# A change to a kernel

A Trainium2 kernel in raw Bass. Each change is traced through the code before it is run; then its result is given, and at the end why.

## The inputs

From the reference program:

~~~python
D_MODEL = 1024
BATCH = 1
SEQ = 512
DEPTH = 2
EXPAND = 2
E_WIDTH = EXPAND * D_MODEL
CONV_W = 3
CHUNK = 128
SG_HEADS = 8
SG_HEAD_DIM = E_WIDTH // SG_HEADS
N_MIXERS = 2
N_A = (DEPTH + 1) // 2
N_B = DEPTH // 2
EPS = 1e-6
kernel_name = "hybrid_shortconv_gmlp_adaln_encoder"
_drawn_inputs = setup_inputs
def setup_inputs(seed: int = 0) -> dict:
    key = jax.random.key(seed)
    ks = jax.random.split(key, 16)
    f32 = jnp.float32
    D, E = D_MODEL, E_WIDTH
    x = jax.random.normal(ks[0], (BATCH, SEQ, D), f32)
    c = jax.random.normal(ks[1], (BATCH, D), f32)
    norm_g = 1.0 + 0.05 * jax.random.normal(ks[2], (DEPTH, D), f32)
    w_mod = 0.2 * D ** -0.5 * jax.random.normal(ks[3], (DEPTH, D, 3 * D), f32)
    b_mod = 0.02 * jax.random.normal(ks[4], (DEPTH, 3 * D), f32)
    a_w_in = D ** -0.5 * jax.random.normal(ks[5], (N_A, D, 4 * E), f32)
    a_w_conv = CONV_W ** -0.5 * jax.random.normal(ks[6], (N_A, E, CONV_W), f32)
    a_w_out = E ** -0.5 * jax.random.normal(ks[7], (N_A, E, D), f32)
    b_w_in = D ** -0.5 * jax.random.normal(ks[8], (N_B, D, 3 * E), f32)
    b_ln_g = 1.0 + 0.05 * jax.random.normal(ks[9], (N_B, E), f32)
    b_ln_b = 0.02 * jax.random.normal(ks[10], (N_B, E), f32)
    b_w_s = CHUNK ** -0.5 * jax.random.normal(ks[11], (N_B, SG_HEADS, CHUNK, CHUNK), f32)
    b_b_s = 1.0 + 0.1 * jax.random.normal(ks[12], (N_B, SG_HEADS, CHUNK), f32)
    b_w_out = E ** -0.5 * jax.random.normal(ks[13], (N_B, E, D), f32)
    final_g = 1.0 + 0.05 * jax.random.normal(ks[14], (D,), f32)
    return {"x": x, "c": c, "norm_g": norm_g, "w_mod": w_mod, "b_mod": b_mod,
            "a_w_in": a_w_in, "a_w_conv": a_w_conv, "a_w_out": a_w_out,
            "b_w_in": b_w_in, "b_ln_g": b_ln_g, "b_ln_b": b_ln_b,
            "b_w_s": b_w_s, "b_b_s": b_b_s, "b_w_out": b_w_out,
            "final_g": final_g}
def setup_inputs(seed=0):
    import zlib
    import numpy as np
    out = dict(_drawn_inputs(seed))
    spreads = {}
    factors = {'norm_g': 5.288, 'b_mod': 3.064, 'b_ln_g': 45.952, 'b_ln_b': 189.746, 'b_b_s': 23.921}
    for name, (base, spread) in spreads.items():
        noise = np.random.default_rng([zlib.crc32(name.encode()), seed]).standard_normal(out[name].shape)
        drawn = base * np.exp(spread * noise) if base else spread * noise
        out[name] = __import__('jax').numpy.asarray(drawn.astype(out[name].dtype))
    for name, factor in factors.items():
        out[name] = (out[name] * factor).astype(out[name].dtype)
    return out
~~~

## The kernel

This version passes the check below. Parts that the changes do not touch are left out, as marked.

~~~python
from contextlib import ExitStack
import numpy as np
import concourse.bass as bass
from concourse import mybir
F32 = mybir.dt.float32
F32R = mybir.dt.float32r
ACT = mybir.ActivationFunctionType
ALU = mybir.AluOpType
P = 128
D = 1024
S = 512
E = 2048
KD = D // P
KE = E // P
NCH = S // P
HALF = S // 2
# ... lines 17 to 24 left out
FREE = 2
# ... lines 26 to 29 left out
OFF = 6
PAIRS = KE // 2
DPAIRS = KD // 2
W_AOUT = 8
# ... lines 34 to 49 left out
WIDE = 120
WIDE_AT = 32
# ... lines 52 to 60 left out
B_1, B_2, B_11 = 0, 2048, 3072
# ... lines 62 to 67 left out
N_W = 3584
# ... lines 69 to 93 left out
C_CONV = C_FG + KD
N_COL = C_CONV + 3 * KE
def build(nc, stream, xt, cols_d, wst_d, bs_d, out):
    ctx = ExitStack()
    with ctx:
        def sb(name, shape, dt=F32):
            return ctx.enter_context(nc.sbuf_tensor(name, shape, dt))
        def sem(name):
            return ctx.enter_context(nc.semaphore(name))
        base = (nc.sbuf_base + 31) // 32 * 32
        sb("arena", [P, 204 * 256])
        def at_kb(name, kb, shape, dt=F32):
            return nc.alloc_sbuf_tensor_at(name, shape, dt, offset=base + 1024 * kb)
        x_s = at_kb("x_s", 0, [P, KD, S])
        w_hi_s = at_kb("w_hi_s", 24, [P, RING, SLOT], F32R)
        w_lo_s = at_kb("w_lo_s", 40, [P, RING, SLOT], F32R)
        x_sq = at_kb("x_sq", 124, [P, KD, S])
        hf = at_kb("hf", 140, [P, KD, S])
        acc_s = at_kb("acc_s", 198, [P, 2, S])
        raw_s = at_kb("raw_s", 92, [P, S_RING, SLOT])
        silu_w = at_kb("silu_w", 188, [P, KD, WIDE])
# ... lines 115 to 122 stand in the diff
        zs = at_kb("zs", 188, [P, 2, S])
        pc = at_kb("pc", 192, [P, 2, 3, HALF])
        acc_a = at_kb("acc_a", 56, [P, 4, HALF])
        acc_b = at_kb("acc_b", 198, [P, 6, HALF])
        w_hi = at_kb("w_hi", 0, [P, RING, SLOT], F32R)
        w_lo = at_kb("w_lo", 16, [P, RING, SLOT], F32R)
        x = at_kb("x", 32, [P, KD, S])
        ws = at_kb("ws", 172, [P, 8, P])
        vn = at_kb("vn", 28, [P, 2, S])
        wh_b = [at_kb(f"wh_b{g}", (32, 0)[g], [P, N_W], F32R) for g in range(2)]
        wl_b = [at_kb(f"wl_b{g}", (46, 14)[g], [P, N_W], F32R) for g in range(2)]
        wt_b = [at_kb(f"wt_b{g}", (46, 14)[g], [P, 2048]) for g in range(2)]
        pc_b = at_kb("pc_b", 198, [P, 2, 3, HALF])
        x_b = at_kb("x_b", 0, [P, KD, S])
        w_hi_b = at_kb("w_hi_b", 28, [P, RING, SLOT], F32R)
        w_lo_b = at_kb("w_lo_b", 44, [P, RING, SLOT], F32R)
        y_hi = at_kb("y_hi", 92, [P, KE, S], F32R)
        y_lo = at_kb("y_lo", 124, [P, KE, S], F32R)
        raw_l = at_kb("raw_l", 60, [P, 4, SLOT])
# ... lines 142 to 149 stand in the diff
        ssum = at_kb("ssum", 196, [P, S])
        cols = sb("cols", [P, N_COL])
        silu_c = sb("silu_c", [P, KD])
        mod = sb("mod", [P, 6 * KD])
        amp = sb("amp", [P, 2 * KD])
        variance = sb("variance", [P, NCH])
        rstd = sb("rstd", [P, NCH])
# ... lines 157 to 162 stand in the diff
        ones = sb("ones", [P, P])
        def fold_src(groups):
            k = ACC_AT[groups[0]]
            return acc_b[:, k:k + len(groups), :] if k < 6 else acc_a[:, k - 6:k - 6 + len(groups), :]
        def fold_dst(groups):
            n = FOLD_AT[groups[0]]
            return tmp[:, 0:2, :].rearrange("p a (k e) -> p (a k) e", e=P)[:, n:n + len(groups), :]
# ... lines 170 to 172 left out
        pp = [ctx.enter_context(nc.psum_tensor(f"pp{b}", [P, S], F32)) for b in range(4)]
        p_aux = ctx.enter_context(nc.psum_tensor("p_aux", [P, 4, S], F32))
        p_small, p_rstd = p_aux[:, 0, :], p_aux[:, 1, :]
        p_pair = [p_aux[:, 2 + u, :] for u in range(2)]
        x_kept = nc.dram_tensor("x_kept", (P, KD, S), F32, kind="Internal").ap()
        x_of = [x, x_b]
        bank_a_b, bank_b_b, bank_c_b = [p_pair[0], p_pair[1]], [pp[2], pp[0]], [pp[3], pp[1]]
# ... lines 180 to 203 left out
        cg_ready, xh_used, sz_ready, bg_used = sem("cg_ready"), sem("xh_used"), sem("sz_ready"), sem("bg_used")
        y_cut = sem("y_cut")
        x_updated = sem("x_updated")
        v_gelu = sem("v_gelu")
        u_done = sem("u_done")
        vn_cut, sv_done, sv_used = sem("vn_cut"), sem("sv_done"), sem("sv_used")
        z_done_b, y_made_b, x_out, x_back = sem("z_done_b"), sem("y_made_b"), sem("x_out"), [sem(f"x_back{k}") for k in range(4)]
# ... lines 211 to 216 stand in the diff
        dve_step = sem("dve_step")
        s_sum, s_hi_cut, s_cut = sem("s_sum"), sem("s_hi_cut"), sem("s_cut")
        neg, lo_begun = sem("neg"), sem("lo_begun")
        b11_hi, b11_cut, b2_in = sem("b11_hi"), sem("b11_cut"), [sem(f"b2_in{par}") for par in range(2)]
        t_sum, t_hi_cut, t_cut = sem("t_sum"), sem("t_hi_cut"), sem("t_cut")
        prod, copied, c_sum = sem("prod"), sem("copied"), sem("c_sum")
# ... lines 223 to 247 left out
        halves = [slice(0, HALF), slice(HALF, S)]
# ... lines 249 to 260 left out
        def of_b(i, g, each, more):
            return 2 * each * i + (each * g + more)
# ... lines 263 to 275 left out
        def _(sp):
# ... lines 277 to 410 left out
            for n in range(DPAIRS):
                sp.wait_ge(out_ready, 2 * n + 2)
                sp.dma_start(out[:, 2 * n:2 * n + 2, halves[0]], x_b[:, 2 * n:2 * n + 2, halves[0]]).then_inc(out_sent, 16)
            for k in range(0, KD, 2):
                sp.wait_ge(out_ready, KD + k + 1)
                sp.dma_start(out[:, k, halves[1]], x_b[:, k, halves[1]]).then_inc(out_sent, 16)
            sp.wait_ge(out_sent, 16 * (DPAIRS + KD))
        @block.gpsimd
        def _(pool):
# ... lines 420 to 432 left out
            def low_b(i, g):
                pool.wait_ge(neg_b, of_b(i, g, 1, 1))
                pool.sem_inc(lo_begun_b, 1)
                pool.dma_start(wl_b[g][:, B_2:B_11].bitcast(F32), raw[:, 2 * g + 1, :],
                               accum_op=ALU.add).then_inc(b2_in_b[g], 16)
            for k in range(N_RSQRT):
# ... lines 439 to 441 left out
                n = NCH if k in (0, 3) else 2
                pool.tensor_tensor(rstd[:, 0:n], variance[:, 0:n], minus_half[:, 0:n], ALU.pow).then_inc(power_ready, 1)
                if k == 0:
                    for n, w in enumerate(BY_DMA):
                        slot = w_at(w)[0]
                        pool.wait_ge(neg_w, n + 1)
                        pool.dma_start(w_lo_s[:, w % 4, :].bitcast(F32), raw[:, slot, :],
                                       accum_op=ALU.add).then_inc(w_lo_in[slot], 16)
                    with pool.Fori(1, PAIRS) as i:
                        for g in range(4):
                            par = g % 2
                            pool.wait_ge(neg, of_pair(i, g, 1, 1))
                            pool.sem_inc(lo_begun, 1)
                            pool.dma_start(wl[par][:, B_2:B_11].bitcast(F32), raw[:, 2 * par + 1, :],
                                           accum_op=ALU.add).then_inc(b2_in[par], 16)
# ... lines 457 to 462 left out
                    pool.wait_ge(sv_used, 2 + KE)
                if k in (0, 3):
                    pool.wait_ge(stat_sum, 1 if k == 0 else 3)
                    pool.memset(ssum[:, :], 0.0).then_inc(sq_added, 1)
        @block.scalar
        def _(act):
# ... lines 469 to 475 stand in the diff
                    act.wait_ge(blocks, 2 * w - (2 * AHEAD - FREE))
                act.activation(to[:, slot[0], :], raw[:, slot[1], :], ACT.Copy).then_inc(hi_cut, 1)
            def cut_hi_start(w):
                slot, land = w_at(w)
                cut_hi(w, (w % 4, slot), land, first=w <= AHEAD, to=w_hi_s)
                if w in BY_DMA:
                    act.activation(w_lo_s[:, w % 4, :], raw[:, slot, :], ACT.Copy, scale=-1.0).then_inc(neg_w, 1)
            def cut_hi_late(n, s, layer=0):
                w = s + AHEAD
                if layer or not isinstance(n, int) or 4 * n + w < W_BUZ:
                    cut_hi(4 * n + w, (w % 4, w % 4), 16 * (n + 15 + w // 4 + layer * UZ_SLOTS // 4), to=(w_hi, w_hi_b)[layer])
            def h_tiles(layer, done, tiles, at):
                for k in tiles:
                    act.wait_ge(h_scaled, done + k + 1)
                    if not layer:
                        for to, by in ((h_hi[:, k, at], h_hi_cut), (hf[:, k, at], h_made)):
                            act.activation(to, hf[:, k, at], ACT.Identity, scale=amp[:, k:k + 1],
                                           bias=mod[:, k:k + 1]).then_inc(by, 1)
                        continue
                    act.activation(staged(layer, k, at), staged(layer, k, at), ACT.Identity,
                                   scale=amp[:, KD * layer + k:KD * layer + k + 1],
                                   bias=mod[:, 3 * KD * layer + k:3 * KD * layer + k + 1]).then_inc(h_made, 1)
                    act.wait_ge(h_made, done + k + 1)
                    act.activation(h_hi[:, k, at], staged(layer, k, at), ACT.Copy).then_inc(h_hi_cut, 1)
# ... lines 500 to 505 left out
            for kp, before, after in ((0, [0], [2]), (1, [1], []), (2, [3, 5], [4, 6]), (3, [7], [])):
                if kp == 0:
# ... lines 508 to 510 left out
                    for st in range(2):
                        ins = act.activation(work[:, 0, P * st:P * (st + 1)], ident[:, :], ACT.Copy,
                                             scale=rstd[:, st:st + 1])
# ... lines 514 to 522 left out
            def whole(i, g):
                par = g % 2
                r = raw[:, 2 * par, :].rearrange("p (k u e) -> p k u e", u=2, e=P)
                return r[:, :, 0, :], wh[par][:, B_11:N_W].rearrange("p (k e) -> p k e", e=P)
            def cut_b11(i, g, first=False):
                b11, hi = whole(i, g)
                act.wait_ge(landed[2 * (g % 2)], of_slot(i, g, W_ROUNDS))
                if first:
                    act.wait_ge(blocks, FREE + (10, 16)[g])
                else:
                    act.wait_ge(prod, made(i, g - 2, "Q1"))
                act.activation(hi, b11, ACT.Copy).then_inc(b11_hi, 1)
            def hi_b2(i, g, first=False):
                par = g % 2
                act.wait_ge(landed[2 * par + 1], of_slot(i, g, W_ROUNDS))
# ... lines 538 to 540 left out
            def neg_b2(i, g):
                par = g % 2
                act.activation(wl[par][:, B_2:B_11], raw[:, 2 * par + 1, :], ACT.Copy, scale=-1.0).then_inc(neg, 1)
# ... lines 544 to 557 left out
            def conv_centre(i, u):
# ... lines 559 to 561 left out
                act.activation(work[:, u, :], tmp[:, 2 + u, :], ACT.Copy,
                               scale=cols[:, bass.ds(2 * i + (C_CONV + KE + u), 1)]).then_inc(conv_mid, 1)
# ... lines 564 to 576 left out
            for u in range(2):
                act.wait_ge(xh_used, u + 1)
                act.activation(work[:, u, :], tmp[:, 2 + u, :], ACT.Copy,
                               scale=cols[:, C_CONV + KE + u:C_CONV + KE + u + 1]).then_inc(conv_first, 1)
# ... lines 581 to 640 left out
            last = PAIRS - 1
# ... lines 642 to 660 left out
            def fold_move(layer, j, s):
# ... lines 662 to 664 left out
                src, dst = fold_src(groups), fold_dst(groups)
# ... lines 666 to 674 left out
            def square_x(layer, j):
                for u in range(2):
                    act.wait_ge(x_updated, 2 * j + (X_STEPS * layer + FREE + u + 2))
# ... lines 678 to 680 left out
            def square_half(layer, half):
                for u in range(2):
                    act.wait_ge(x_updated, X_STEPS * layer + FREE + 1 + 6 + 2 * half + u + 1)
# ... lines 684 to 693 left out
            for n in range(2):
                act.activation(rs_bc[:, n * S:(n + 1) * S], p_pair[n][:, :], ACT.Copy).then_inc(sv_used, 1)
            last = W_AOUT // 4 + DPAIRS - 1
# ... lines 697 to 710 left out
            def v_gelus(c, sts, wait):
                for st in sts:
                    act.wait_ge(*wait(st))
                    part = y32[:, 4 * c:4 * c + 4, P * st:P * (st + 1)] if isinstance(c, int) else \
                        y32[:, bass.ds(4 * c, 4), P * st:P * (st + 1)]
                    act.activation(part, v_bank(st)[:, :].rearrange("p (m e) -> p m e", e=P), ACT.Gelu).then_inc(v_gelu, 1)
# ... lines 717 to 721 left out
            def hi_s_b(n):
                act.wait_ge(s_sum_b, (1, 2, 4, 3)[n])
                act.activation(s_hi[:, n, :, :], s_f[:, n, :, :], ACT.Copy).then_inc(s_hi_cut_b, 1)
            def free_b(i, g, name):
                if not isinstance(i, int) or i:
                    act.wait_ge(prod_b, made_b(i - 1, g, name))
                elif g:
                    act.wait_ge(blocks, FREE + 2 * W_BUZ)
                else:
                    act.wait_ge(x_out, 64)
            def cut_b11_b(i, g):
# ... lines 733 to 735 left out
                act.activation(wh_b[g][:, B_11:N_W].rearrange("p (k e) -> p k e", e=P), r[:, :, 0, :],
                               ACT.Copy).then_inc(b11_hi_b, 1)
            def hi_b2_b(i, g):
                act.wait_ge(landed[2 * g + 1], landed_b(i))
                free_b(i, g, "Q3")
                act.activation(wh_b[g][:, B_2:B_11], raw[:, 2 * g + 1, :], ACT.Copy)
            def neg_b2_b(g):
                act.activation(wl_b[g][:, B_2:B_11], raw[:, 2 * g + 1, :], ACT.Copy, scale=-1.0).then_inc(neg_b, 1)
            def hi_t_b(i, g, n):
                act.wait_ge(t_sum_b, of_b(i, g, 3, (1, 3)[n]))
                free_b(i, g, "Q4")
                at = slice(1024 * n, 1024 * (n + 1))
                act.activation(wh_b[g][:, at], wt_b[g][:, at], ACT.Copy).then_inc(t_hi_cut_b, 1)
# ... lines 749 to 755 stand in the diff
                    act.activation(tmp[:, 2 + u, :], tmp[:, 2 + u, :], ACT.Gelu, scale=(1.0, -1.0)[u]).then_inc(u_done, 1)
            def silu_z_b(i):
                for u in range(2):
                    act.wait_ge(c_sum_b, of_b(i, 1, 3, OFF + 2 + u))
                    act.activation(tmp[:, u, :], tmp[:, u, :], ACT.Silu, scale=(1.0, -1.0)[u]).then_inc(z_done_b, 1)
            for c in range(1, 4):
# ... lines 762 to 765 left out
                if c == 3:
                    cut_b11_b(0, 0)
                    hi_b2_b(0, 0)
                    neg_b2_b(0)
                    hi_t_b(0, 0, 0)
                    hi_t_b(0, 0, 1)
                v_gelus(c, range(NCH), lambda st: (blocks, 8 * c + (FREE + 2 * W_BV + 6 + st // 2 + 1)))
            def beside_u(i):
                copy_p_b(i, 0, 0)
                cut_b11_b(i, 1)
                if isinstance(i, int) and i == 0:
                    copy_p_b(i, 0, 1)
                    hi_t_b(i, 1, 0)
                else:
# ... lines 780 to 799 stand in the diff
            with act.Fori(1, PAIRS - 1) as i:
                beside_u(i)
                beside_z(i)
            last = PAIRS - 1
            beside_u(last)
            def cut_hi_first_b(w):
                act.wait_ge(landed[w % 4], 16 * (w // 4 + 15 + UZ_SLOTS // 4))
                act.wait_ge(prod_b, made_b(PAIRS - 1, 1, "Q5"))
                act.activation(w_hi_b[:, w % 4, :], raw[:, w % 4, :], ACT.Copy).then_inc(hi_cut, 1)
            def y_high_b(n, name):
                act.wait_ge(prod_b, made_b(PAIRS - 1, 1, name))
                act.wait_ge(y_made_b, n + 1)
                act.activation(y_hi[:, 2 * n:2 * n + 2, :], y32[:, 2 * n:2 * n + 2, :], ACT.Copy).then_inc(y_hi_cut, 1)
            copy_p_b(last, 1, 0)
            copy_p_b(last, 1, 1)
            y_high_b(1, "Q6")
            gelu_u(last)
            y_high_b(0, "Q5")
            cut_hi_first_b(W_BOUT)
            copy_p_b(last, 1, 2)
# ... lines 820 to 836 left out
            for k in range(1, KD, 2):
                act.wait_ge(out_ready, KD + k + 1)
                act.dma_start(out[:, k, halves[1]], x_b[:, k, halves[1]]).then_inc(out_sent, 16)
        @block.tensor
        def _(pe):
            for s in free_at_start["pe"]:
                pe.sem_inc(s, FREE)
            def unit(out, stationary, rhs_hi, rhs_lo, kts, first, last, beside=None):
                for n, kt in enumerate(kts):
                    hi, lo = stationary(n)
# ... lines 847 to 850 left out
                    mm = pe.matmul(out, lo, rhs_hi(kt), start=False, stop=last and n == len(kts) - 1)
# ... lines 852 to 860 left out
            def column(layer, j, n):
# ... lines 862 to 873 left out
                if t is None:
                    k = FOLD_AT[group]
                    mm = pe.matmul(p_small[:, at:at + 2], tmp[:, k // 4, P * (k % 4):P * (k % 4 + 1)], side[:, :],
                                   start=True, stop=True)
                else:
                    mm = pe.matmul(p_small[:, at + t:at + t + 1], group_acc(group)[:, P * t:P * (t + 1)], ones[:, 0:1],
# ... lines 880 to 882 left out
            def half_sums(layer, half):
# ... lines 884 to 888 left out
                for st in range(2):
                    mm = pe.matmul(p_half[half][:, st:st + 1], work[:, 1, HALF + P * st:HALF + P * (st + 1)],
# ... lines 891 to 895 left out
            def start_columns(kp):
                pe.wait_ge(s_used, 4 * (kp + 1) - sum(S_DIRECT[:kp + 1]))
                for t in range(4):
                    mm = pe.matmul(small(kp)[t], acc_s[:, kp % 2, P * t:P * (t + 1)], ones[:, 0:1],
                                   start=not S_DIRECT[kp], stop=True, skip_group_check=S_DIRECT[kp] > 0)
                mm.then_inc(acc_used, 1)
            def direct_columns(kp, j):
                slot, land = s_at(kp, j)
                pe.wait_ge(ms_in[slot], land)
                for n in range(2):
                    for t in range(4):
                        mm = pe.matmul(p_small[:, WIDE_AT + WIDE * t:WIDE_AT + WIDE * (t + 1)],
                                       raw_s[:, slot, S * n + P * t:S * n + P * (t + 1)], silu_w[:, 2 * j + n, :],
                                       start=j == 0 and n == 0 and t == 0, stop=False, skip_group_check=True)
                mm.then_inc(direct_done, 1)
# ... lines 911 to 915 left out
            for st in range(NCH):
                mm = pe.matmul(p_rstd[:, st:st + 1], ssum[:, P * st:P * (st + 1)], ones[:, 0:1], start=True, stop=True)
            mm.then_inc(stat_sum, 1)
# ... lines 919 to 925 left out
            for kp in range(4):
                w = (0, 1, 3, 4)[kp]
                pe.wait_ge(hi_cut, CUT_ORDER.index(w) + 1)
                def part(b, u, n, stationary, moving, start, stop):
# ... lines 930 to 932 left out
                for n in range(2):
# ... lines 934 to 942 left out
                    for b in range(2):
                        for u in range(2):
                            mm = part(b, u, n, w_hi_s, h_lo, False, k == KD - 1)
                        if n == 1:
                            mm.then_inc(blocks, 1)
# ... lines 948 to 951 left out
                for u in range(2):
                    for n in range(2):
                        k = 2 * kp + n
                        at = slice(256 * (k % 4) + P * u, 256 * (k % 4) + P * (u + 1))
                        mm = unit(p_pair[u][:, :], lambda _: (w_hi_s[:, w % 4, at], w_lo_s[:, w % 4, at]),
                                  rows(h_hi), rows(h_lo), (k,), k == 0, k == KD - 1)
                    if kp % 2:
                        mm.then_inc(blocks, 1)
# ... lines 960 to 962 left out
            for w in (6, 7):
                pe.wait_ge(*low_made(w))
                for u in range(2):
                    unit(pp[2 + u][:, :], weights(w % 4, u, (w_hi_s, w_lo_s)), rows(h_hi), rows(h_lo),
                         range(4 * (w - 6), 4 * (w - 5)), w == 6, w == 7).then_inc(blocks, 1)
            pe.wait_ge(sz_ready, 2)
            def product(out, at, width, par, hi_of, lo_of, fresh, layer=0):
                for k in range(4):
                    hi, lo = (a[par][:, at + width * k:at + width * k + P] for a in ((wh, wl), (wh_b, wl_b))[layer])
                    pe.matmul(out, hi, hi_of(k), start=fresh and k == 0, stop=False, skip_group_check=not fresh)
# ... lines 973 to 978 stand in the diff
                return [lambda k, a=a: a[:, n, k, :] for a in (s_hi, s_lo)]
            N1, S2, S3, S4 = range(4)
            left, right = halves
            def q1(i, g):
                pe.wait_ge(b11_cut, of_pair(i, g, 1, 1))
                pe.wait_ge(copied, of_pair(i, g, 3, OFF - 3))
                product(bank_a[g % 2][:, left], B_11, P, g % 2, *own(0, 0), True)
            def q5(i, g):
                pe.wait_ge(t_cut, of_pair(i, g, 2, 1))
                pe.wait_ge(c_sum, of_pair(i, g, 3, OFF - 3))
# ... lines 989 to 991 left out
                product(bank_c[g % 2][:, left], 0, P, g % 2, *summed(N1), True)
            def q6(i, g):
                pe.wait_ge(t_cut, of_pair(i, g, 2, 2))
                pe.wait_ge(copied, of_pair(i, g, 3, OFF + 1))
                pe.wait_ge(s_cut, 2)
                product(bank_a[g % 2][:, left], 1024, P, g % 2, *summed(S2), False)
            def q7(i, g):
                pe.wait_ge(copied, of_pair(i, g, 3, OFF + 2))
                pe.wait_ge(s_cut, 3)
                product(bank_a[g % 2][:, left], 512, P, g % 2, *summed(S3), False)
            def q2(i, g):
                pe.wait_ge(b2_in[g % 2], of_slot(i, g, 0))
                pe.wait_ge(c_sum, of_pair(i, g, 3, OFF - 4))
# ... lines 1005 to 1009 left out
            def q3(i, g):
                pe.wait_ge(c_sum, of_pair(i, g, 3, OFF + 1))
# ... lines 1012 to 1037 left out
            def out_slot(layer, w0, j, s):
                pe.wait_ge(consumed, 4 * j + (w0 + s + Q_MINUS_W + 1))
                pe.wait_ge(y_cut, PAIRS * layer + 2 * (s + 1) + FREE)
            def out_product(layer, w0, j):
                for s in range(4):
                    out_slot(layer, w0, j, s)
                    for u in range(2):
                        if s == 0:
                            pe.wait_ge(x_updated, 2 * j + (X_STEPS * layer + FREE + u))
# ... lines 1047 to 1051 left out
            def last_out_product(layer, w0):
                for half in range(2):
                    for s in range(4):
                        out_slot(layer, w0, DPAIRS - 1, s)
                        for u in range(2):
                            if s == 0 and half == 1:
                                pe.wait_ge(x_updated, X_STEPS * layer + FREE + 6 + u)
                            mm = unit(pp[last_bank(layer, half) + u][:, 0:HALF], weights(s, u, out_ring[layer]), rows(y_hi, halves[half]),
                                      rows(y_lo, halves[half]), range(4 * s, 4 * s + 4), s == 0, s == 3)
                            if half == 1:
                                mm.then_inc(blocks, 1)
                            elif s == 3:
                                mm.then_inc(half_done, 1)
# ... lines 1065 to 1068 left out
            for j in range(DPAIRS - 1):
                if j == 0:
                    pe.wait_ge(copied, OFF + 3 * 4 * (PAIRS - 1))
                    pe.wait_ge(c_sum, OFF + 3 * 4 * (PAIRS - 1) - 3)
                out_product(0, W_AOUT, j)
            pe.wait_ge(ws_in, 16)
            for n in range(2):
                mm = pe.matmul(p_pair[n].rearrange("q (h p) -> q h p", p=P), ones[:, :], ws[:, 4 * n:4 * n + 4, :],
                               start=True, stop=True)
            mm.then_inc(rs_summed, 1)
            pe.wait_ge(c_sum, OFF + 3 * 4 * (PAIRS - 1))
# ... lines 1080 to 1087 left out
            for half in range(2):
                if half == 0:
                    pe.wait_ge(x_updated, X_STEPS + FREE - 2)
                else:
                    pe.wait_ge(x_updated, X_STEPS + FREE)
                for s in range(4):
                    pe.wait_ge(consumed, W_BV + s + Q_MINUS_W + 1)
                    for n in range(2):
                        pe.wait_ge(h_cut, KD * (1 + half) + 2 * s + n + 1)
                        for st in (2 * half, 2 * half + 1):
                            mm = v_tile(st, s, n)
                            if half == 1 and n == 1:
                                mm.then_inc(blocks, 1)
# ... lines 1101 to 1103 left out
                    if half == 0 and s == 2:
                        broadcast(p_half[1][:, 0:HALF], 4, slice(HALF, S))
                if half == 0:
                    mm.then_inc(half_done, 2)
            with pe.Fori(1, 4) as c:
                for s in range(4):
                    pe.wait_ge(consumed, 4 * c + (W_BV + s + Q_MINUS_W + 1))
                    for st in range(NCH):
                        if s == 0:
                            pe.wait_ge(v_gelu, 4 * c + (st - 3))
                        for n in range(2):
                            mm = v_tile(st, s, n)
                        if st % 2:
                            mm.then_inc(blocks, 1)
# ... lines 1118 to 1124 stand in the diff
                pe.wait_ge(v_gelu, (14, 16)[g])
                product(bank_c_b[g][:, left], 0, P, g, *summed(N1), True, 1)
# ... lines 1127 to 1136 stand in the diff
                product(bank_b_b[g][:, left], B_2, 2 * P, g, *own(0, 1), True, 1)
            def uq4(i, g):
                product(bank_b_b[g][:, right], 1536, P, g, *own(1, 1), True, 1)
            def uq3(i, g):
                pe.wait_ge(c_sum_b, of_b(i, g, 3, OFF + 1))
                product(bank_c_b[g][:, left], B_2 + P, 2 * P, g, *summed(S4), False, 1)
            def mix(i):
                pe.wait_ge(sv_used, 2 * i + 2)
                pe.wait_ge(vn_cut, 4 * i + 4)
                for u in range(2):
                    for n in range(NCH):
                        at = slice(P * n, P * (n + 1))
                        mm = pe.matmul(p_aux[:, u, at], vn[:, u, at], ws[:, bass.ds(i, 1), :].rearrange("q h p -> q (h p)"),
                                       start=True, stop=True)
                    mm.then_inc(sv_done, 1)
# ... lines 1152 to 1169 left out
            pe.wait_ge(c_sum_b, OFF + 3 * (2 * PAIRS - 1))
            for j in range(DPAIRS - 1):
                out_product(1, W_BOUT, j)
            pe.wait_ge(c_sum_b, OFF + 3 * 2 * PAIRS)
            last_out_product(1, W_BOUT)
            half_sums(1, 1)
            keep_clock(WARM_END)
            for st in range(2):
                broadcast(p_half[1][:, P * st:P * (st + 1)], 6 + st, slice(HALF + P * st, HALF + P * (st + 1)))
        @block.vector
        def _(dve):
            for s in free_at_start["dve"]:
                dve.sem_inc(s, FREE)
# ... lines 1183 to 1188 stand in the diff
                at[0] = at[0] + 1
                return at[0]
            def after(n):
                dve.wait_ge(dve_step, n)
            def loop(start, end, steps, body):
                base = at[0]
                with dve.Fori(start, end) as i:
# ... lines 1196 to 1200 left out
            def cut_lo(n, slot, hi=w_hi, lo=w_lo):
                dve.wait_ge(hi_cut, n)
                dve.tensor_tensor(lo[:, slot[0], :], raw[:, slot[1], :], f32(hi[:, slot[0], :]),
                                  ALU.subtract).then_inc(consumed, 1)
# ... lines 1205 to 1211 left out
            def start_tile(kp, kt):
                (slot, land), n = s_at(kp, kt // 2), kt % 2
                a, w = acc_s[:, kp % 2, :], raw_s[:, slot, S * n:S * (n + 1)]
# ... lines 1215 to 1230 left out
            def mod_half(src, landed_at, group, half, n, wait_acc=None):
                dve.wait_ge(*landed_at)
                if wait_acc is not None:
# ... lines 1234 to 1372 left out
            def t_sums(i, g):
                par = g % 2
# ... lines 1375 to 1386 left out
            def b11_low(i, g):
                par = g % 2
                dve.wait_ge(b11_hi, of_pair(i, g, 1, 1))
                part = raw[:, 2 * par, :].rearrange("p (k u e) -> p u k e", u=2, e=P)[:, 0, :, :]
                lo, hi = (a[par][:, B_11:N_W].rearrange("p (k e) -> p k e", e=P) for a in (wl, wh))
                dve.tensor_tensor(lo, part, f32(hi), ALU.subtract).then_inc(b11_cut, 1)
            def t_low(i, g, n):
                par, part = g % 2, slice(1024 * n, 1024 * (n + 1))
# ... lines 1395 to 1571 left out
            def fold_add(layer, j, s):
# ... lines 1573 to 1575 left out
                src, dst = fold_src(groups), fold_dst(groups)
# ... lines 1577 to 1641 left out
            def v_parts(c, sts):
                for st in sts:
                    dve.wait_ge(v_gelu, 4 * c + (st + 1))
                    part = y32[:, 4 * c:4 * c + 4, P * st:P * (st + 1)] if isinstance(c, int) else \
                        y32[:, bass.ds(4 * c, 4), P * st:P * (st + 1)]
                    step(dve.bn_stats(bstat[:, st, bass.ds(c, 1), :], part))
            def s_part(n, k):
                def part(a, t, kh):
# ... lines 1650 to 1668 left out
            def s_low_b(n):
                dve.wait_ge(s_hi_cut_b, n + 1)
                dve.tensor_tensor(s_lo[:, n, :, :], s_f[:, n, :, :], f32(s_hi[:, n, :, :]),
                                  ALU.subtract).then_inc(s_cut_b, 1)
            def t_sums_b(i, g):
                for half in range(2):
                    dve.wait_ge(landed[2 * g + half], landed_b(i))
                if isinstance(i, int) and i == 0:
                    if g:
                        dve.wait_ge(blocks, FREE + 2 * W_BUZ)
                    else:
                        dve.wait_ge(x_out, 64)
                b1 = raw[:, 2 * g, :].rearrange("p (k u e) -> p u k e", u=2, e=P)
                b_2 = raw[:, 2 * g:2 * g + 2, :].rearrange("p s (k u e) -> p s u k e", u=2, e=P)[:, :, 1, :, :]
                b2 = raw[:, 2 * g + 1, :].rearrange("p (k u e) -> p u k e", u=2, e=P)
                t1, t3, t2, t4 = (wt_b[g][:, 512 * n:512 * (n + 1)].rearrange("p (k e) -> p k e", e=P) for n in range(4))
                dve.tensor_tensor(wt_b[g][:, 0:1024].rearrange("p (u k e) -> p u k e", u=2, e=P), b1, b_2,
                                  ALU.add).then_inc(t_sum_b, 1)
                dve.wait_ge(t_sum_b, of_b(i, g, 3, 1))
                dve.tensor_tensor(t2, t1, b2[:, 1, :, :], ALU.add).then_inc(t_sum_b, 1)
                dve.wait_ge(t_sum_b, of_b(i, g, 3, 2))
                dve.tensor_tensor(t4, t2, b2[:, 0, :, :], ALU.add).then_inc(t_sum_b, 1)
            def b11_low_b(i, g):
                dve.wait_ge(b11_hi_b, of_b(i, g, 1, 1))
                part = raw[:, 2 * g, :].rearrange("p (k u e) -> p u k e", u=2, e=P)[:, 0, :, :]
                lo, hi = (a[g][:, B_11:N_W].rearrange("p (k e) -> p k e", e=P) for a in (wl_b, wh_b))
                dve.tensor_tensor(lo, part, f32(hi), ALU.subtract).then_inc(b11_cut_b, 1)
            def t_low_b(i, g, n):
                part = slice(1024 * n, 1024 * (n + 1))
                dve.wait_ge(t_hi_cut_b, of_b(i, g, 2, n + 1))
                dve.tensor_tensor(wl_b[g][:, part], wt_b[g][:, part], f32(wh_b[g][:, part]),
                                  ALU.subtract).then_inc(t_cut_b, 1)
            gates_b = [tmp[:, 2:4, :], tmp[:, 0:2, :]]
            def c_22_b(i, g):
                dve.wait_ge(prod_b, made_b(i, g, "Q5"))
                dve.wait_ge(copied_b, of_b(i, g, 3, OFF + 3))
                dve.tensor_tensor(gates_b[g][:, 1, halves[1]], bank_c_b[g][:, 0:HALF], pc_b[:, g, 1, :],
                                  ALU.add).then_inc(c_sum_b, 1)
            def c_first_b(i, g):
                dve.wait_ge(prod_b, made_b(i, g, "Q4"))
                dve.tensor_tensor(gates_b[g][:, 0, :], bank_b_b[g][:, :],
                                  pc_b[:, g, 0:2, :].rearrange("p a e -> p (a e)"), ALU.add).then_inc(c_sum_b, 1)
            def c_12_b(i, g):
                dve.wait_ge(prod_b, made_b(i, g, "Q3"))
                dve.tensor_tensor(gates_b[g][:, 1, halves[0]], bank_c_b[g][:, 0:HALF], pc_b[:, g, 2, :],
                                  ALU.add).then_inc(c_sum_b, 1)
            def cut_lo_first_b(w):
                cut_lo(w + 1, (w % 4, w % 4), w_hi_b, w_lo_b)
            def layer_b_v(c):
# ... lines 1718 to 1724 left out
                if c == 3:
                    t_sums_b(0, 0)
                    b11_low_b(0, 0)
                    t_low_b(0, 0, 0)
                    t_low_b(0, 0, 1)
                v_parts(c, range(NCH))
# ... lines 1731 to 1733 left out
            v_parts(0, range(2, NCH))
            for c in range(1, 4):
                layer_b_v(c)
            for st in range(NCH):
                if st == 0:
                    after(at[0])
                step(dve.bn_aggr(mv[:, st, :], bstat[:, st, :, :]))
            after(at[0])
            rsqrt(4, mv[:, :, 1], 1.0, NCH)
            t_sums_b(0, 1)
# ... lines 1744 to 1759 stand in the diff
                        out=term[:, u, :], in0=rs_bc[:, bass.ds(P * i, P)],
                        scalar=cols[:, bass.ds(2 * i + (C_LNB + u), 1)], in1=bs_bc[:, bass.ds(P * i, P)],
                        op0=ALU.mult, op1=ALU.add)))
                if not isinstance(i, int) or i > 0:
                    dve.wait_ge(y_made_b, i)
                for u in range(2):
                    dve.wait_ge(sv_done, 2 * i + (FREE + u + 1))
                    after(n[u])
                    tb = term[:, u, :].unsqueeze(1).broadcast_to([P, NCH, P])
                    dve.scalar_tensor_tensor(out=work[:, u, :].rearrange("p (b e) -> p b e", e=P),
# ... lines 1770 to 1775 stand in the diff
                step(dve.tensor_tensor(work[:, :, :], work[:, :, :], tmp[:, 2:4, :], ALU.mult))
            def times_z(i, n):
                after(n)
                dve.wait_ge(z_done_b, 2 * i + 2)
                out = y32[:, 2 * i:2 * i + 2, :] if isinstance(i, int) else y32[:, bass.ds(2 * i, 2), :]
                dve.tensor_tensor(out, work[:, :, :], tmp[:, 0:2, :], ALU.mult).then_inc(y_made_b, 1)
            def while_u(i):
# ... lines 1783 to 1813 stand in the diff
            while_u(0)
            both(0)
# ... lines 1816 to 1827 stand in the diff
            cut_lo_first_b(W_BOUT + 1)
            times_u(last)
            y_low(PAIRS + 2)
            y_low(PAIRS + 3)
            c_first_b(last, 1)
            c_12_b(last, 1)
# ... lines 1834 to 1836 left out
            times_z(last, at[0])
# ... lines 1838 to 1853 left out
            for half in range(2):
# ... lines 1855 to 1858 left out
                for k in range(KD):
                    xa = x_b[:, k, halves[half]]
                    dve.scalar_tensor_tensor(out=xa, in0=xa, scalar=cols[:, C_FG + k:C_FG + k + 1],
                                             in1=p_half[half][:, 0:HALF], op0=ALU.mult,
                                             op1=ALU.mult).then_inc(out_ready, 1)
def _slot(w, row, col, n_tiles, width):
    part = w[row:row + n_tiles * P, col:col + width].reshape(n_tiles, P, width)
# ... lines 1866 to 1923 left out
~~~

## The check

Each version is built for the chip and then run in the instruction-level simulator with its race detector on. The run must end, and the outputs must be finite and agree with the reference within bounds. A version can fail by a data race, a semaphore race, a deadlock, NaN or inf, wrong values, a read of memory that it has not written, or a refusal by the build. The simulator fills memory that was never written with NaN and refuses most reads of bytes that still belong to an earlier tile.

## Change 1, to the kernel above

~~~diff
--- before.py
+++ after.py
@@ -115,8 +115,8 @@
         wh = [at_kb(f"wh{par}", 28 * par, [P, N_W], F32R) for par in range(2)]
         wl = [at_kb(f"wl{par}", 28 * par + 14, [P, N_W], F32R) for par in range(2)]
         wt = [at_kb(f"wt{par}", 28 * par + 14, [P, 2048]) for par in range(2)]
-        s_hi = at_kb("s_hi", 92, [P, 4, 4, HALF], F32R)
-        s_lo = at_kb("s_lo", 108, [P, 4, 4, HALF], F32R)
+        s_both = at_kb("s_both", 92, [P, 2, 4, 4, HALF], F32R)
+        s_hi, s_lo = (s_both[:, n, :, :, :] for n in range(2))
         s_f = at_kb("s_f", 108, [P, 4, 4, HALF])
         y32 = at_kb("y32", 124, [P, KE, S])
         raw_m = at_kb("raw_m", 172, [P, SLOT])
@@ -142,8 +142,8 @@
         rs_bc = at_kb("rs_bc", 188, [P, 8 * P])
         bs_bc = at_kb("bs_bc", 192, [P, 8 * P])
         term = at_kb("term", 196, [P, 2, P])
-        h_hi = at_kb("h_hi", 60, [P, KD, S], F32R)
-        h_lo = at_kb("h_lo", 76, [P, KD, S], F32R)
+        h_both = at_kb("h_both", 60, [P, 2, KD, S], F32R)
+        h_hi, h_lo = (h_both[:, n, :, :] for n in range(2))
         raw = at_kb("raw", 156, [P, RING, SLOT])
         tmp = at_kb("tmp", 176, [P, 4, S])
         work = at_kb("work", 184, [P, 2, S])
@@ -157,6 +157,7 @@
         ln_rstd = sb("ln_rstd", [P, NCH])
         bstat = sb("bstat", [P, NCH, 4, 6])
         mv = sb("mv", [P, NCH, 2])
+        minus_mean = sb("minus_mean", [P, NCH])
         ident = sb("ident", [P, P])
         minus_half = sb("minus_half", [P, NCH])
         side = sb("side", [P, 2])
@@ -211,6 +212,7 @@
         s_sum_b, s_hi_cut_b, s_cut_b = sem("s_sum_b"), sem("s_hi_cut_b"), sem("s_cut_b")
         t_sum_b, t_hi_cut_b, t_cut_b = sem("t_sum_b"), sem("t_hi_cut_b"), sem("t_cut_b")
         b11_hi_b, b11_cut_b, b2_in_b = sem("b11_hi_b"), sem("b11_cut_b"), [sem(f"b2_in_b{g}") for g in range(2)]
+        ln_ready, half_copied_b = sem("ln_ready"), sem("half_copied_b")
         neg_b, lo_begun_b = sem("neg_b"), sem("lo_begun_b")
         prod_b, copied_b, c_sum_b = sem("prod_b"), sem("copied_b"), sem("c_sum_b")
         out_ready, out_sent = sem("out_ready"), sem("out_sent")
@@ -469,7 +471,6 @@
             for s in free_at_start["act"]:
                 act.sem_inc(s, FREE)
             act.sem_inc(copied, OFF)
-            act.sem_inc(copied_b, OFF)
             def cut_hi(w, slot, land, first=False, to=w_hi):
                 act.wait_ge(landed[slot[1]], land)
                 if not first:
@@ -749,7 +750,16 @@
             def copy_p_b(i, g, n):
                 act.wait_ge(prod_b, made_b(i, g, ("Q1", "Q6", "Q7")[n]))
                 act.wait_ge(c_sum_b, of_b(i, g, 3, OFF - 3))
-                act.activation(pc_b[:, g, (0, 2, 1)[n], :], bank_a_b[g][:, 0:HALF], ACT.Copy).then_inc(copied_b, 1)
+                act.activation(pc_b[:, g, (0, 2, 1)[n], :], bank_a_b[g][:, 0:HALF], ACT.Copy).then_inc(half_copied_b, 1)
+            def normalise(i):
+                if isinstance(i, int) and i == 0:
+                    act.wait_ge(ln_ready, 1)
+                act.wait_ge(sv_done, 2 * i + FREE)
+                for st in range(NCH):
+                    at_st = slice(P * st, P * (st + 1))
+                    src = y32[:, 2 * i:2 * i + 2, at_st] if isinstance(i, int) else y32[:, bass.ds(2 * i, 2), at_st]
+                    act.activation(vn[:, :, at_st], src, ACT.Identity, scale=ln_rstd[:, st:st + 1],
+                                   bias=minus_mean[:, st:st + 1]).then_inc(vn_cut, 1)
             def gelu_u(i):
                 for u in range(2):
                     act.wait_ge(c_sum_b, of_b(i, 0, 3, OFF + 2 + u))
@@ -780,20 +790,21 @@
                     hi_t_b(i, 1, 0)
                     copy_p_b(i, 0, 1)
                 hi_t_b(i, 1, 1)
+                normalise(i)
+                copy_p_b(i, 0, 2)
                 hi_b2_b(i, 1)
-                copy_p_b(i, 0, 2)
                 neg_b2_b(1)
                 if not isinstance(i, int) or i:
                     silu_z_b(i - 1)
             def beside_z(i):
                 copy_p_b(i, 1, 0)
                 cut_b11_b(i + 1, 0)
+                copy_p_b(i, 1, 1)
+                hi_b2_b(i + 1, 0)
+                neg_b2_b(0)
                 hi_t_b(i + 1, 0, 0)
-                copy_p_b(i, 1, 1)
                 hi_t_b(i + 1, 0, 1)
-                hi_b2_b(i + 1, 0)
                 copy_p_b(i, 1, 2)
-                neg_b2_b(0)
                 gelu_u(i)
             beside_u(0)
             beside_z(0)
@@ -973,6 +984,19 @@
                     pe.matmul(out, hi, lo_of(k), start=False, stop=False, skip_group_check=not fresh)
                     mm = pe.matmul(out, lo, hi_of(k), start=False, stop=k == 3, skip_group_check=not fresh)
                 mm.then_inc((prod, prod_b)[layer], 1)
+            def wide_product(bank, at, width, par, both_of, fresh):
+                for k in range(4):
+                    hi, lo = (a[par][:, at + width * k:at + width * k + P] for a in (wh_b, wl_b))
+                    both = both_of(k)
+                    def high(start):
+                        return pe.matmul(bank.rearrange("p (a e) -> p a e", e=HALF), hi, both, start=start, stop=k == 3,
+                                         skip_group_check=True)
+                    if k == 0:
+                        high(fresh)
+                    mm = pe.matmul(bank[:, 0:HALF], lo, both[:, 0, :], start=False, stop=False, skip_group_check=True)
+                    if k:
+                        mm = high(False)
+                mm.then_inc(prod_b, 1)
             def own(t, kh):
                 return [lambda k, a=a: a[:, 4 * kh + k, halves[t]] for a in (h_hi, h_lo)]
             def summed(n):
@@ -1118,7 +1142,7 @@
             def uq1(i, g):
                 pe.wait_ge(b11_cut_b, of_b(i, g, 1, 1))
                 pe.wait_ge(copied_b, of_b(i, g, 3, OFF - 3))
-                product(bank_a_b[g][:, left], B_11, P, g, *own(0, 0), True, 1)
+                wide_product(bank_a_b[g][:, :], B_11, P, g, lambda k: h_both[:, :, k, left], True)
             def uq5(i, g):
                 pe.wait_ge(t_cut_b, of_b(i, g, 2, 1))
                 pe.wait_ge(c_sum_b, of_b(i, g, 3, OFF - 3))
@@ -1127,10 +1151,10 @@
             def uq6(i, g):
                 pe.wait_ge(t_cut_b, of_b(i, g, 2, 2))
                 pe.wait_ge(copied_b, of_b(i, g, 3, OFF + 1))
-                product(bank_a_b[g][:, left], 1024, P, g, *summed(S2), False, 1)
+                wide_product(bank_a_b[g][:, :], 1024, P, g, lambda k: s_both[:, :, S2, k, :], False)
             def uq7(i, g):
                 pe.wait_ge(copied_b, of_b(i, g, 3, OFF + 2))
-                product(bank_a_b[g][:, left], 512, P, g, *summed(S3), False, 1)
+                wide_product(bank_a_b[g][:, :], 512, P, g, lambda k: s_both[:, :, S3, k, :], False)
             def uq2(i, g):
                 pe.wait_ge(b2_in_b[g], 16 * i + 16)
                 pe.wait_ge(c_sum_b, of_b(i, g, 3, OFF - 4))
@@ -1183,6 +1207,7 @@
             dve.sem_inc(x_updated, 1)
             dve.sem_inc(c_sum, OFF)
             dve.sem_inc(c_sum_b, OFF)
+            dve.sem_inc(copied_b, OFF)
             at = [0]
             def step(ins):
                 ins.then_inc(dve_step, 1)
@@ -1744,16 +1769,15 @@
             b11_low_b(0, 1)
             dve.wait_ge(power_ready, 4)
             after(step(dve.tensor_copy(ln_rstd[:, :], rstd[:, :])))
+            dve.scalar_tensor_tensor(out=minus_mean[:, :], in0=mv[:, :, 0], scalar=-1.0, in1=ln_rstd[:, :],
+                                     op0=ALU.mult, op1=ALU.mult).then_inc(ln_ready, 1)
             dve.wait_ge(bs_in, 16)
             dve.wait_ge(sv_used, 2)
-            def normalise(i):
-                dve.wait_ge(sv_done, 2 * i + FREE)
-                for st in range(NCH):
-                    at_st = slice(P * st, P * (st + 1))
-                    src = y32[:, 2 * i:2 * i + 2, at_st] if isinstance(i, int) else y32[:, bass.ds(2 * i, 2), at_st]
-                    dve.tensor_scalar(vn[:, :, at_st], src, mv[:, st, 0:1], ln_rstd[:, st:st + 1], ALU.subtract,
-                                      ALU.mult).then_inc(vn_cut, 1)
-            def mixed(i):
+            def add_p(i, g, n):
+                part = pc_b[:, g, (0, 2, 1)[n], :]
+                dve.wait_ge(half_copied_b, of_b(i, g, 3, n + 1))
+                dve.tensor_tensor(part, part, bank_a_b[g][:, halves[1]], ALU.add).then_inc(copied_b, 1)
+            def mixed(i, between=None):
                 n = []
                 for u in range(2):
                     n.append(step(dve.scalar_tensor_tensor(
@@ -1770,6 +1794,8 @@
                                              in0=p_aux[:, u, :].rearrange("p (b e) -> p b e", e=P),
                                              scalar=cols[:, bass.ds(2 * i + (C_LNG + u), 1)], in1=tb,
                                              op0=ALU.mult, op1=ALU.add).then_inc(sv_used, 1)
+                    if u == 0 and between is not None:
+                        add_p(*between)
             def times_u(i):
                 dve.wait_ge(sv_used, 2 * i + 4)
                 dve.wait_ge(u_done, 2 * i + 2)
@@ -1783,31 +1809,37 @@
                 later = not isinstance(i, int) or i > 0
                 if later:
                     c_first_b(i - 1, 1)
+                    t_sums_b(i, 1)
+                add_p(i, 0, 0)
                 if later:
-                    t_sums_b(i, 1)
                     b11_low_b(i, 1)
                     c_12_b(i - 1, 1)
-                    mixed(i - 1)
+                    mixed(i - 1, (i, 0, 1))
+                else:
+                    add_p(i, 0, 1)
                 t_low_b(i, 1, 0)
                 if later:
                     times_u(i - 1)
-                t_low_b(i, 1, 1)
+                add_p(i, 0, 2)
                 if later:
                     after(at[0])
                 c_22_b(i, 0)
-                normalise(i)
+                t_low_b(i, 1, 1)
             def while_z(i):
+                add_p(i, 1, 0)
                 c_first_b(i, 0)
+                c_12_b(i, 0)
+                add_p(i, 1, 1)
                 t_sums_b(i + 1, 0)
                 b11_low_b(i + 1, 0)
-                c_12_b(i, 0)
                 if not isinstance(i, int) or i > 0:
                     times_z(i - 1, at[0])
-                t_low_b(i + 1, 0, 0)
-                t_low_b(i + 1, 0, 1)
+                add_p(i, 1, 2)
                 if not isinstance(i, int) or i > 0:
                     dve.wait_ge(y_made_b, i)
                 c_22_b(i, 1)
+                t_low_b(i + 1, 0, 0)
+                t_low_b(i + 1, 0, 1)
             def both(i):
                 while_z(i)
                 while_u(i + 1)
@@ -1816,12 +1848,15 @@
             loop(1, PAIRS - 1, 2 + 1, both)
             last = PAIRS - 1
             dve.sem_inc(x_updated, 1)
+            add_p(last, 1, 0)
             c_first_b(last, 0)
             c_12_b(last, 0)
+            add_p(last, 1, 1)
             times_z(last - 1, at[0])
             y_low(PAIRS + 1, PAIRS + 1)
             mixed(last)
             y_low(PAIRS, PAIRS + 2)
+            add_p(last, 1, 2)
             dve.wait_ge(y_made_b, last)
             c_22_b(last, 1)
             cut_lo_first_b(W_BOUT)
~~~

### Trace

1. Hunks, in order.
   - `s_both` at 92 KB and `h_both` at 60 KB replace four tensors; the old names become views.
   - New `minus_mean` [P, 4], and new semaphores `ln_ready` and `half_copied_b`.
   - `sem_inc(copied_b, OFF)` moves from ACT to DVE.
   - `copy_p_b` now increments `half_copied_b`. `normalise` moves from DVE to ACT (vn, y32, `vn_cut`).
   - `beside_u` and `beside_z` are reordered.
   - `wide_product` serves `uq1`, `uq6` and `uq7`, over all 512 columns of `bank_a_b[g]`.
   - DVE gains `minus_mean`, `add_p` and `mixed(..., between)`. `while_u` and `while_z` are reordered, and the tail gains three `add_p` calls.

2. Do the views keep their bytes? One half of `s_both` is 4*4*256*4 = 16 KB, so hi is at 92..108 and lo at 108..124. One half of `h_both` is 8*512*4 = 16 KB: 60..76 and 76..92. These are the old addresses and the F32R dtype is kept. Overlaps with `s_f` (108) and `y_hi` (92) are unchanged. `minus_mean` adds 16 bytes; C_FG, from which N_COL is computed, is cut, so no total can be formed. Closed.

3. Is `wide_product` arithmetically the same?
   - For `uq1`, `h_both[:, :, k, left]` is [P, 2, 256] and the output is [P, 2, 256]: 512 fp32, one bank, at the matmul limit.
   - k=0: `high(True)` writes left = hi·hi and right = hi·lo, then lo·hi adds to left.
   - k=1..3: lo·hi on left, then `high(False)` on both. k=3 ends with stop=True over all columns.
   - The three terms of the old `product` are left + right.
   - The Trainium skill's PSUM page says a first matmul clears the whole bank's bits and sets those of its columns. The only start=True covers both halves, so every later matmul accumulates.
   - `uq6` and `uq7` pass False and continue the same running sums, on s_both S2 and S3 with the old weight offsets.
   `prod_b` still rises once per product, so `made_b` holds. Closed.

4. Do snapshot and `add_p` join correctly? ACT copies left into `pc_b[:, g, (0,2,1)[n], :]`; DVE waits for `half_copied_b` at `of_b(i, g, 3, n + 1)`. For (0,0) that is 1, 2, 3; for (0,1) 4, 5, 6; for (3,1) 22, 23, 24. ACT copies in that order from zero. `add_p` has one SBUF and one PSUM input, which is legal. It adds right, then raises `copied_b`.

5. Can the next product overwrite right before it is read? `uq6` waits for 6i+3g+7, which with the start value 6 needs the first `add_p`; `uq7` needs the second. `uq1` of group G=2i+g waits for 3G+3, meaning all adds through group G-2, the last user of that bank. ACT's next read of the bank waits for a product that itself waited for the previous add, and the add waits for ACT's copy. ACT and DVE are never together in one bank here. Closed.

6. Are the readers of `pc_b` ordered? `c_22_b` waits for `copied_b` OFF+3, and `c_first_b` and `c_12_b` of that group come later on DVE. ACT rewrites `pc_b[g]` after `c_sum_b` 3G+3, all sums of group G-2. `copied_b` now has only DVE increments, so its initial OFF and its adds share one source. Closed.

7. `normalise` on ACT: who makes its inputs? `ln_rstd` is written, `after(step(...))` waits, then the `minus_mean` instruction raises `ln_ready`. `mv` was covered by an earlier `after(at[0])`. The value is -mean*rstd, so Identity gives x*rstd - mean*rstd, as before. y32 was written by ACT Gelu; DVE's `bn_stats` waited for v_gelu 16 before `ln_ready`, so even the same-engine read is ordered by semaphore.

8. vn sits at 28..32 KB. `normalise(i)` waits for `sv_done` 2i+2, the complete mix(i-1). For i=0 ACT's last `v_gelus` already waited for the final `blocks`, so the V matmuls on an older weight ring there have ended. `times_z(i)` overwrites y32 only after `mixed(i)`, which waits for mix(i), which waits for `vn_cut` 4i+4. Closed.

9. First trip, for a deadlock. DVE's `b11_low_b(0,1)` needs ACT's `cut_b11_b(0,1)`, which follows only `copy_p_b(0,0,0)`; that needs Q1 and initial credits. DVE then raises `ln_ready` and enters `while_u(0)`: add 0, add 1, `t_low_b(0,1,0)`, add 2. ACT supplies copy 0, copy 1, both `hi_t_b`, normalise (sv_done 2 is the initial credit), copy 2. Q6 and Q7 take adds 0 and 1. No cycle.

10. Middle trip, i=3, u side.
   - DVE: `c_first_b(2,1)`, `t_sums_b(3,1)`, add 0, `b11_low_b(3,1)`, `c_12_b(2,1)`, `mixed(2)` u=0, add 1, u=1, `t_low_b(3,1,0)`, `times_u(2)`, add 2, `c_22_b(3,0)`, `t_low_b(3,1,1)`.
   - ACT: copy 0, `cut_b11_b(3,1)`, `hi_t_b(3,1,0)`, copy 1, `hi_t_b(3,1,1)`, normalise(3), copy 2.
   - Each wait is met by an earlier item, provided PE issues mix(2) before `uq7(3,0)`, which now needs add 1 behind `mixed(2)` u=0.

11. The PE schedule is left out. In the printed tail of the unchanged code, `mixed(last)` precedes `c_22_b(last,1)`, and `uq3(last,1)` needs that sum, so mix(last) is inside the last z group. `cut_hi_first_b` writes 28..32, vn's bytes, behind `Q5` of (last,1), which points to mix even before Q5 there. The same placement in each trip puts mix(2) before group (3,0). The loop body itself is unseen, so some risk remains.

12. z side, i=3. DVE: add 0, `c_first_b(3,0)`, `c_12_b(3,0)`, add 1, `t_sums_b(4,0)`, `b11_low_b(4,0)`, `times_z(2)`, add 2, `c_22_b(3,1)`, two `t_low_b`. ACT: copy 0, `cut_b11_b(4,0)`, copy 1, `hi_b2_b`, `neg_b2_b`, two `hi_t_b(4,0)`, copy 2. `hi_t_b` needs `t_sums_b`, which needs only add 1. Both orders agree. `wt_b[0]` is rewritten after `c_first_b(3,0)` waited for Q4, and `wt_b[1]` in step 10 after `c_first_b(2,1)`.

13. `neg_b2_b(0)` now precedes `hi_t_b`, so `b2_in_b` no longer implies that `t_sums_b` has read raw slot 1. Could SP reload it too early? SP's waits are cut. The passing code already had this order for (0,0): `hi_b2_b`, `neg_b2_b(0)`, then `hi_t_b`, so its reload must have been ordered after `t_sums_b(0,0)` by another wait. `hi_b2_b` keeps its Q3 wait, which covers `wl_b`. Closed as far as printed.

14. Step counts: a loop trip has two term steps and one `times_u`, 2+1; `add_p` and `minus_mean` use other semaphores. `c_22_b(i,0)` still follows `after(at[0])`, and `c_22_b(i,1)` the `y_made_b` wait.

15. Tail: DVE add 0, sums, add 1, `times_z`, `y_low`, `mixed`, `y_low`, add 2. ACT: copy 0, copy 1, `y_high_b(1)`, `gelu_u`, `y_high_b(0)`, `cut_hi_first_b`, copy 2. Q6 has add 0 and Q7 has add 1, and `gelu_u` needs sums already made. No cycle.

16. Weighing: no fault was found. The riskiest new access is DVE's read of the right half of `bank_a_b`, closed by `copied_b` in `uq6`, `uq7` and `uq1`. What remains is a possible deadlock from mix's unseen place on PE, which the tail's ordering argues against. The forecast is a pass.

Verdict before the run: it passes the check (chance of passing: 84 in 100).

### Result

The version passed the check. It also gave the right result on a Trainium2 chip.

## Why change 1 passed

A near version deadlocked:

~~~text
DeadlockException: Deadlock detected!
simulate(): machine quiescent with 22 timeline(s) still parked — deadlock:
  Core 0: DVE waits for ACT, ACT waits for DVE.
  The program has branches, so an instruction said to be still to come may never run.
  Core 0: DVE is stuck at I-5197 (TensorTensor, kernel.py:1779): half_copied_b (Sem181) is 4 and must be >= 5. ACT I-1359 (Activation, kernel.py:753) would add 1, but c
~~~

From that version to this one:

~~~diff
--- before.py
+++ after.py
@@ -800,10 +800,10 @@
                 copy_p_b(i, 1, 0)
                 cut_b11_b(i + 1, 0)
+                copy_p_b(i, 1, 1)
+                hi_b2_b(i + 1, 0)
+                neg_b2_b(0)
                 hi_t_b(i + 1, 0, 0)
-                copy_p_b(i, 1, 1)
                 hi_t_b(i + 1, 0, 1)
-                hi_b2_b(i + 1, 0)
                 copy_p_b(i, 1, 2)
-                neg_b2_b(0)
                 gelu_u(i)
             beside_u(0)
~~~

The riskiest place is the first `beside_z(0)` against `while_z(0)`. DVE now runs `add_p(i, 1, 1)` before `t_sums_b(i + 1, 0)`. That add waits for `half_copied_b` at `of_b(0, 1, 3, 2)` = 5, the increment of `copy_p_b(0, 1, 1)`.

In the near version, ACT had `hi_t_b(i + 1, 0, 0)` in front of that copy. It waits for `t_sum_b` at `of_b(1, 0, 3, 1)` = 7, while groups (0,0) and (0,1) have given only 6. The seventh comes from `t_sums_b(1, 0)`, behind DVE's add. The message shows this: `half_copied_b` is 4 and must be >= 5, with DVE and ACT waiting for each other. It names the ACT instruction that would add 1 and is cut off before ACT's own wait. `hi_t_b(i + 1, 0, 0)` is the only call that the repair takes out from between the fourth and the fifth copy, and it waits for a semaphore that DVE raises, so that is where ACT was parked.

Here `copy_p_b(i, 1, 1)` stands before both `hi_t_b` calls, so the fifth increment no longer waits for `t_sums_b(1, 0)`. It needs Q6, whose wait on `copied_b` needs add 0, and that add stands earlier on DVE. The kernel before the change could keep the old ACT order because DVE had no `add_p`: `copy_p_b` raised `copied_b` itself, and `t_sums_b(i + 1, 0)` waited for no copy of that group's Q6.

The deciding rule comes from the code and from the Trainium skill's PSUM page: ScalarE and VectorE queues are strict FIFO, so a parked wait blocks everything behind it.

The trace in hindsight. The forecast was right. Step 12 decided it: `hi_t_b` needs `t_sums_b`, which needs add 1, and copy 1 now comes first. It did not say that the old ACT order would have closed a cycle.

Recounted: `half_copied_b` 22, 23, 24 for (3,1), `copied_b` 6i+3g+7 in `uq6`, and three steps per loop trip.

Steps 10 and 11 guessed at mix's place in the unseen PE loop; the pass settles that it causes no deadlock. Step 13 rested on SP's left-out waits and argued from the passing order; the clean race-detector run settles that for the simulator. The right result on the chip was reported separately.

To carry over. When a change makes one in-order engine wait for another's copy before producing something that other engine also waits for, write both engines' orders for one trip side by side and check that the copy precedes the consumer's wait.
